# A change to a kernel

A Trainium2 kernel in raw Bass. Each change is traced through the code before it is run; then its result is given, and at the end why.

## The inputs

From the reference program:

~~~python
D_MODEL = 1024
BATCH = 1
SEQ = 128
DEPTH = 1
DEC_BATCH = 1
DEC_SEQ = 512
PAST_LEN = 128
GRID_W = 64
GLA_HEADS = 4
GLA_DK = D_MODEL // 16
GLA_DV = D_MODEL // 8
GLA_WIDTH = GLA_HEADS * GLA_DV
GATE_RANK = 16
GATE_NORM = 16.0
CHUNK = 64
POOL_WINDOWS = (2, 4, 8, 16)
POOL_GROUPS = 4
POOL_WIDTH = D_MODEL // 2
POOL_GC = POOL_WIDTH // POOL_GROUPS
MIX_WIDTH = GLA_WIDTH + POOL_WIDTH
N_EXPERTS = 16
CAPACITY_FACTOR = 2
D_FF_EXPERT = ((8 * D_MODEL // 3 + 127) // 128) * 128
SPLITS = (GLA_HEADS * GLA_DK, GLA_HEADS * GLA_DK, GLA_WIDTH, GLA_WIDTH, GATE_RANK, GATE_RANK, POOL_WIDTH)
IN_COLS = sum(SPLITS)
EPS = 1e-6
kernel_name = "hybrid_gla_pool_ecmoe_diffusion_step"
_drawn_inputs = setup_inputs
def setup_inputs(seed: int = 0) -> dict:
    key = jax.random.key(seed)
    ks = jax.random.split(key, 24)
    f32 = jnp.float32
    D = D_MODEL
    nrm = lambda k, shape, s: jax.random.normal(k, shape, f32) * s
    st_shape = (DEC_BATCH, DEPTH, GLA_HEADS, GLA_DK, GLA_DV)
    return {
        "x_prompt": nrm(ks[0], (BATCH, SEQ, D), 1.0),
        "x_sample": nrm(ks[1], (DEC_BATCH, DEC_SEQ, D), 1.0),
        "state_gla_fwd": nrm(ks[2], st_shape, 1.0),
        "state_gla_bwd": nrm(ks[3], st_shape, 1.0),
        "c": nrm(ks[4], (DEC_BATCH, D), 1.0),
        "c_ctx": nrm(ks[5], (D,), 1.0),
        "norm_mix_g": 1.0 + nrm(ks[6], (DEPTH, D), 0.02),
        "w_ada": nrm(ks[7], (DEPTH, D, 6 * D), 0.5 * D ** -0.5),
        "b_ada": nrm(ks[8], (DEPTH, 6 * D), 0.02),
        "w_in": nrm(ks[9], (DEPTH, D, IN_COLS), D ** -0.5),
        "w_a_up_f": nrm(ks[10], (DEPTH, GATE_RANK, GLA_HEADS * GLA_DK), GATE_RANK ** -0.5),
        "b_a_f": nrm(ks[11], (DEPTH, GLA_HEADS * GLA_DK), 0.1),
        "w_a_up_b": nrm(ks[12], (DEPTH, GATE_RANK, GLA_HEADS * GLA_DK), GATE_RANK ** -0.5),
        "b_a_b": nrm(ks[13], (DEPTH, GLA_HEADS * GLA_DK), 0.1),
        "gla_norm_g": 1.0 + nrm(ks[14], (DEPTH, GLA_DV), 0.02),
        "w_pool": nrm(ks[15], (DEPTH, POOL_GROUPS, POOL_GC, POOL_GC), POOL_GC ** -0.5),
        "pool_scale": 1.0 + nrm(ks[16], (DEPTH, POOL_WIDTH), 0.1),
        "w_out": nrm(ks[17], (DEPTH, MIX_WIDTH, D), MIX_WIDTH ** -0.5),
        "norm_ffn_g": 1.0 + nrm(ks[18], (DEPTH, D), 0.02),
        "w_router": nrm(ks[19], (DEPTH, D, N_EXPERTS), D ** -0.5),
        "w_e_gate": nrm(ks[20], (DEPTH, N_EXPERTS, D, D_FF_EXPERT), D ** -0.5),
        "w_e_up": nrm(ks[21], (DEPTH, N_EXPERTS, D, D_FF_EXPERT), D ** -0.5),
        "w_e_down": nrm(ks[22], (DEPTH, N_EXPERTS, D_FF_EXPERT, D), D_FF_EXPERT ** -0.5),
        "final_norm_g": 1.0 + nrm(ks[23], (D,), 0.02),
    }
def setup_inputs(seed=0):
    import zlib
    import numpy as np
    out = dict(_drawn_inputs(seed))
    spreads = {}
    factors = {'state_gla_fwd': 8.0,
     'state_gla_bwd': 8.0,
     'gla_norm_g': 8.0,
     'norm_ffn_g': 8.0,
     'final_norm_g': 2.905}
    for name, (base, spread) in spreads.items():
        noise = np.random.default_rng([zlib.crc32(name.encode()), seed]).standard_normal(out[name].shape)
        drawn = base * np.exp(spread * noise) if base else spread * noise
        out[name] = __import__('jax').numpy.asarray(drawn.astype(out[name].dtype))
    for name, factor in factors.items():
        out[name] = (out[name] * factor).astype(out[name].dtype)
    return out
~~~

## The kernel

This version passes the check below. Parts that the changes do not touch are left out, as marked.

~~~python
from contextlib import ExitStack
import concourse.bass as bass
from concourse import mybir
F32 = mybir.dt.float32
F32R = mybir.dt.float32r
U32 = mybir.dt.uint32
ALU = mybir.AluOpType
ACT = mybir.ActivationFunctionType
AX_X = mybir.AxisListType.X
P = 128
D = 1024
KD = D // P
L_LAT, L_CTX = 512, 128
T_LAT = L_LAT // P
TILES = T_LAT + 1
NTOK = L_LAT + L_CTX
LAT, CTX = 0, 1
# ... lines 18 to 27 left out
UNIT = 2048
RAW_SLOTS = 11
PRE_RING = 3
SPLIT = 3
# ... lines 32 to 36 left out
RING, EXP_UNIT = 12, 3 * D
EXP_UNITS = 24
ADA_FIRST = 4
ADA_BLOCKS = 6 * D // 512
ADA_ORDER = (0, 2, 1, 3)
PRE = [("ada", b, kh) for b in ADA_ORDER[2:] for kh in range(2)]
WIN_BLOCKS = (0, 512, 1568, 1024)
WIN0 = len(PRE) - 1
# ... lines 45 to 56 stand in the diff
NSPLIT = WIN_UNITS + 4
# ... lines 58 to 66 stand in the diff
    return n - WIN0 if n < ADA0 else WIN_UNITS + n - WOUT0 + 1
def pre_split(n):
    if n < ADA0:
        return (split_count(n) - 1) % SPLIT
    return n - WOUT0
# ... lines 72 to 78 stand in the diff
    order = []
    for ph in range(PHASES):
        order += [(kind, ph, q) for kind in ("gate", "up") for q in range(4)]
    return order + [("down", ph, q) for ph in range(PHASES) for q in range(4)]
BODY = expert_units()
assert len(BODY) == EXP_UNITS and EXP_UNITS % RING == 0
# ... lines 85 to 90 left out
def build(nc, x_prompt, x_sample, state_fwd, state_bwd, c, c_ctx, norm_mix_g, w_ada, b_ada, w_in,
# ... lines 92 to 95 left out
    with ctx:
        base = (nc.sbuf_base + 63) // 64 * 64
        KB = 1024
        RAW = base
        HT = RAW + PRE_RING * UNIT * 4
        ST = HT + 40 * KB
        SPL = RAW + RAW_SLOTS * UNIT * 4
        DR = SPL + 2 * SPLIT * UNIT * 4
        EX = DR + 40 * KB
        L0 = RAW + RING * EXP_UNIT * 4
        assert L0 == DR + 8 * KB
        def at(name, shape, dt, offset):
            return nc.alloc_sbuf_tensor_at(name, shape, dt, offset=offset)
        raw = at("raw", [P, RAW_SLOTS, UNIT], F32, RAW)
        ring = at("ring", [P, RING, EXP_UNIT], F32, RAW)
        w_hi = at("w_hi", [P, SPLIT, UNIT], F32R, SPL)
        w_lo = at("w_lo", [P, SPLIT, UNIT], F32R, SPL + SPLIT * UNIT * 4)
# ... lines 113 to 126 left out
        parts_of = keep("parts_of", [P, 2])
# ... lines 128 to 136 left out
        modrow_at = here[0]
        modrow = keep("modrow", [P, 2, 512])
# ... lines 139 to 148 left out
        gfc = at("gfc", [P, 256], F32, late + 10 * KB)
        x_all = at("x_all", [P, TILES, D], F32, ST)
        zaT = at("zaT", [4 * RANK + 1, NTOK], F32, ST + 20 * KB)
        vecs = at("vecs", [V_ROWS, P], F32, ST + 23 * KB)
        lt = at("lt", [P, TILES, 512], F32, ST)
        S = at("S", [P, 24, HP, DV], F32, ST)
# ... lines 155 to 160 stand in the diff
        w0_hi = at("w0_hi", [P, UNIT], F32R, DR)
        w0_lo = at("w0_lo", [P, UNIT], F32R, DR + 8 * KB)
        junk = at("junk", [P, D], F32, late + 8 * KB)
        hT = at("hT", [P, KD, NTOK], F32, DR + 20 * KB)
        proj = at("proj", [P, TILES, 4, 512], F32, DR)
        mix = at("mix", [P, TILES, 2, KD, P], F32R, DR)
# ... lines 167 to 175 left out
        pT = at("pT", [P, 4, NTOK], F32, HT + 30 * KB)
        ojunk = at("ojunk", [P, P], F32, EX + K_POOL * 4 + 2 * KB)
        mrows = at("mrows", [48, P], F32, EX + K_POOL * 4 + 2560)
        wtmp = at("wtmp", [P, 512], F32, EX + K_POOL * 4)
        xn2 = at("xn2", [P, TILES, D], F32, HT)
        xT = at("xT", [P, KD, P], F32, HT + 20 * KB)
# ... lines 182 to 189 stand in the diff
        hid = at("hid", [P, ROW_TILES, GCOLS], F32, L0 + 10368)
        hidT = at("hidT", [P, PHASES, ROW_TILES, DC, TOK], F32, L0 + 14592)
        yab = at("yab", [P, 512], F32, L0 + 23040)
        yc = at("yc", [P, 256], F32, L0 + 25088)
        ycw = at("ycw", [P, D], F32, L0 + 26 * KB)
# ... lines 195 to 226 left out
        psum = ctx.enter_context(nc.psum_tensor("bank", [P, 8, 512], F32))
        bank = [psum[:, n, :] for n in range(8)]
        def last_bank(t):
            b = (0, 2, 4, 6, 0)[t]
            return psum[:, b:b + 2, :].rearrange("p b n -> p (b n)")
        def hT_part(lo, k):
# ... lines 233 to 243 stand in the diff
        def mix_at(m):
            return (m + HEADS) % KD
        def o_bank(t, par):
            b = bank[(0, 1, 2)[t // 2] if par == 0 else (3, 4, 7)[t // 2]]
            return b[:, t % 2 * 256:t % 2 * 256 + 256].rearrange("p (h v) -> p h v", h=HP)
        xs_dram = nc.dram_tensor("xs_dram", (NTOK, D), F32).ap()
        xn2_dram = nc.dram_tensor("xn2_dram", (NTOK, D), F32).ap()
        acc_dram = nc.dram_tensor("acc_dram", (NTOK + TOK - CAP_CTX, D), F32).ap()
        rows_dram = nc.dram_tensor("rows_dram", (3, 2, D), F32).ap()
        def sem(name):
            return ctx.enter_context(nc.semaphore(name))
        vec_in, id_in, const_in, pos_in, w0_in = map(sem, ("vec_in", "id_in", "const_in", "pos_in", "w0_in"))
# ... lines 256 to 263 stand in the diff
        hi_done, lo_done, unit_used = map(sem, ("hi_done", "lo_done", "unit_used"))
        act_step, dve_step, pool_step = map(sem, ("act_step", "dve_step", "pool_step"))
        cleared, pool_turn = sem("cleared"), sem("pool_turn")
        padded = sem("padded")
        vecT_ps, vecT_sb, cond_set, parts_set = map(sem, ("vecT_ps", "vecT_sb", "cond_set", "parts_set"))
        x_pos, x_sq, x_rt, x_norm = map(sem, ("x_pos", "x_sq", "x_rt", "x_norm"))
        xT_act, xT_dve = map(sem, ("xT_act", "xT_dve"))
        mod_row, mod_ps, mod_done, gate_ps, gate_out, gate_in, gatef_sb = map(sem, ("mod_row", "mod_ps", "mod_done", "gate_ps", "gate_out", "gate_in", "gatef_sb"))
        xT_ps, hl_done, hc_done, h_hi, h_lo = map(sem, ("xT_ps", "hl_done", "hc_done", "h_hi", "h_lo"))
        wza_h, wza_l, za_ps, za_sb = map(sem, ("wza_h", "wza_l", "za_ps", "za_sb"))
        la_ps, la_abs, la_exp, la_min, la_ln, la_done = map(sem, ("la_ps", "la_abs", "la_exp", "la_min", "la_ln", "la_done"))
        win_ps, evac_act, evac_dve = map(sem, ("win_ps", "evac_act", "evac_dve"))
        g_s1, g_exp, g_kst, g_attn, g_kstT, g_mask, g_kcopy, g_kv, g_kvs = map(sem, (
            "g_s1", "g_exp", "g_kst", "g_attn", "g_kstT", "g_mask", "g_kcopy", "g_kv", "g_kvs"))
        scan_done, o_ps, o_sq, o_rt, o_n = map(sem, ("scan_done", "o_ps", "o_sq", "o_rt", "o_n"))
        p_ps, p_sb, m_ps, m_hi, m_lo = map(sem, ("p_ps", "p_sb", "m_ps", "m_hi", "m_lo"))
        wo_ps, wo_ev, x2_sq, x2_rt, x2_n = map(sem, ("wo_ps", "wo_ev", "x2_sq", "x2_rt", "x2_n"))
        xt_ps, xt_act, xt_dve, lg_ps, wrt_set, brow_ps, brow_set = map(sem, (
# ... lines 282 to 288 stand in the diff
        silu_done, hid_done, hT_done, y_done, gate_set = map(sem, ("silu_done", "hid_done", "hT_done", "y_done", "gate_set"))
        y_free = sem("y_free")
        f_sq, f_rt, f_done, f_add, own_ps, own_set = map(sem, ("f_sq", "f_rt", "f_done", "f_add", "own_ps", "own_set"))
        def rows(ap):
            return ap.rearrange("(k p) n -> p k n", p=P)
        def pre_source(n):
            kind, b, kh = PRE[n]
            if kind == "ada":
                w, c0 = w_ada[0], b * 512
            elif kind == "win":
                w, c0 = w_in[0], WIN_BLOCKS[b]
            else:
                w, c0 = w_out[0], b * 512
            return rows(w[kh * 512:(kh + 1) * 512, c0:c0 + 512])
# ... lines 303 to 306 left out
                return w_e_down[0, first:EXPERTS][e, cols, :].rearrange("(p c) n -> p c n", c=DC)[:, rows_, :]
            w = (w_e_up if kind == "up" else w_e_gate)[0, first:EXPERTS]
            return w[e, :, cols].rearrange("(p c) n -> p c n", c=CH)[:, rows_, :]
        def ring_unit(j):
            kind, _, q = BODY[j]
# ... lines 312 to 318 stand in the diff
            lo, hi = (0, L_LAT) if s == LAT else (L_LAT, NTOK)
            return dram[lo:hi, :].rearrange("(t p) d -> p t d", p=P)
        def mix_scale(m):
            return vecT[:, V_GGLA:V_GGLA + 1] if m < HEADS else vecT[:, V_PSC + m - HEADS:V_PSC + m - HEADS + 1]
        POOL_MIX, POOL_CTX = ((4, 5), (6, 2), (7, 7), (5, 1)), 4
# ... lines 324 to 326 left out
        def _(sp):
            def load(dst, src, done):
                sp.dma_start(dst, src).then_inc(done, 16)
            for row, v, n in ((V_C, c[0], KD), (V_CCTX, c_ctx, KD), (V_BADA, b_ada[0], 48), (V_GMIX, norm_mix_g[0], KD)):
                load(vecs[row:row + n, :], v.rearrange("(k p) -> k p", p=P), vec_in)
            for q in range(4):
                b, kh = ADA_ORDER[q // 2], q % 2
                load(ada_f[q].rearrange("p (k n) -> p k n", k=4), rows(w_ada[0, kh * 512:(kh + 1) * 512, b * 512:(b + 1) * 512]), ada_in[q])
            load(raw[:, W0_SLOT, :].rearrange("p (k n) -> p k n", k=4), rows(w_in[0, 0:512, WIN_BLOCKS[0]:WIN_BLOCKS[0] + 512]), w0_in)
            for n in range(NPRE):
                if n >= FRONT:
                    last = [q for q in range(n) if pre_slot(q) == pre_slot(n)]
                    if last and PRE[last[-1]][0] == "ada":
                        _, b, kh = PRE[last[-1]]
# ... lines 341 to 349 stand in the diff
                    for h in range(2):
                        sp.dma_start(gfab[64 * h:64 * h + 64, :], b_ada[0:1, 5 * D + 512 * h:5 * D + 512 * h + 512].broadcast_to([64, 512])).then_inc(gate_bias, 16)
                    for q in range(4):
                        sp.dma_start(gfc[32 * q:32 * q + 32, :], b_ada[0:1, 5 * D + 256 * q:5 * D + 256 * q + 256].broadcast_to([32, 256])).then_inc(gate_bias, 16)
                if n == FRONT - 1:
                    load(wza[:, :, :], rows(w_in[0, :, 1536:1568]), small_in)
                    load(wpool[:, :, :], w_pool[0].rearrange("g c d -> c g d"), small_in)
                    load(wrt[:, :, :], rows(w_router[0]), small_in)
                    load(const[:, P:K_COLS], consts[:, P:K_COLS], const_in)
            def expert_load(j, e, first):
                load(ring_unit(j), expert_source(e, first, *BODY[j]), ring_full[EXP_SLOTS[j % RING]])
            def fill(n):
# ... lines 362 to 382 stand in the diff
                else:
                    sp.wait_ge(unit_used, unit(j - RING, 0) + 1)
                expert_load(j, 0, 0)
            with sp.Fori(0, EXPERTS - 1) as i:
                for j in range(EXP_UNITS):
                    sp.wait_ge(unit_used, unit(j - RING + EXP_UNITS, i) + 1)
                    expert_load(j, i, 1)
            sp.wait_ge(unit_used, unit(RING + 1, EXPERTS - 1) + 1)
            sp.wait_ge(scattered, 32 * (EXPERTS - 1))
            for t in range(TILES):
                load(acc_sb[:, t, :], acc_dram[t * P:(t + 1) * P, :], tile_in[t])
            sp.dma_start(fin_g[:, :], final_norm_g.unsqueeze(0).broadcast_to([P, D])).then_inc(fin_in, 16)
            for t in range(TILES):
                sp.wait_ge(f_done, t + 1)
                dst = y_sample[0, t * P:(t + 1) * P, :] if t < T_LAT else y_prompt[0]
                load(dst, acc_sb[:, t, :], out_done)
            sp.wait_ge(out_done, 16 * TILES)
        @block.gpsimd
        def _(pool):
# ... lines 402 to 421 left out
            pool.wait_ge(mod_done, ADA_FIRST + 1)
            pool.dma_start(tile_rows(xs_dram, LAT), x_all[:, 0:T_LAT, :]).then_inc(xs_out, 16)
            pool.wait_ge(xs_out, 16)
            pool.wait_ge(la_done, TILES)
            for direction, st in ((0, state_fwd), (1, state_bwd)):
                t, ch = (0, 0) if direction == 0 else (T_LAT - 1, 1)
                slot = state_slot(t, ch, direction, True)
                for hp in range(HP):
                    pool.dma_start(S[:, slot, hp, :], st[0, 0, 2 * hp:2 * hp + 2].rearrange("a d v -> (a d) v")).then_inc(state_in, 16)
                slot = state_slot(T_LAT, 0 if direction == 0 else 1, direction, True)
                nc.gpsimd.memset(S[:, slot, :, :], 0.0).then_inc(cleared, 1)
            pool.wait_ge(scan_done, HP)
            for direction, out in ((0, out_fwd), (1, out_bwd)):
                slot = state_slot(T_LAT, 1 if direction == 0 else 0, direction, False)
                for hp in range(HP):
                    pool.dma_start(out[0, 0, 2 * hp:2 * hp + 2].rearrange("a d v -> (a d) v"), S[:, slot, hp, :]).then_inc(state_in, 16)
            pool.wait_ge(mod_row, ADA_BLOCKS - 1)
# ... lines 439 to 442 left out
            for st in range(2):
                pool.dma_start(gate_a[:, st, :], rows_dram[0, st:st + 1, :].broadcast_to([P, D])).then_inc(gate_in, 16)
            pool.wait_ge(o_ps, TILES)
            pool.wait_ge(state_in, 16 * 8)
            pool.dma_start(x2[:, 0:T_LAT, :], tile_rows(xs_dram, LAT)).then_inc(x_back, 16)
# ... lines 448 to 454 left out
            for t in range(TILES):
                tok = slice(t * P, (t + 1) * P)
                pool.wait_ge(wo_ev, 2 * t + 2)
                pool.dma_start(acc_dram[tok, :], x2[:, t, :]).then_inc(acc_out, 16)
                if t == 0:
                    pool.dma_start(acc_dram[NTOK:, :], x2[0:TOK - CAP_CTX, t, :]).then_inc(acc_out, 16)
                pool.wait_ge(x2_n, t + 1)
                pool.dma_start(xn2_dram[tok, :], xn2[:, t, :]).then_inc(xn2_out, 16)
            pool.wait_ge(xn2_out, 16 * TILES)
            def gather(t, idx):
# ... lines 465 to 471 stand in the diff
            pool.wait_ge(idx_sb, 2)
            gather(2, idxG[:, 2:3])
            pool.wait_ge(idx_sb, 4)
            nc.gpsimd.memset(ycw[:, :], 0.0).then_inc(padded, 1)
            step(nc.gpsimd.tensor_copy(idx_f[:, :], idxS[:, 2 * EXPERTS - 2:2 * EXPERTS]))
# ... lines 477 to 515 left out
        def _(act):
# ... lines 517 to 524 left out
            def high(u):
                act.wait_ge(raw_full[pre_slot(u)], 16 * (pre_loads(pre_slot(u), u) + 1))
                if pre_split(u) < SPLIT:
                    if slot_user(u) is not None:
                        act.wait_ge(unit_used, split_count(slot_user(u)))
# ... lines 530 to 532 left out
                hi = w_hi[:, pre_split(u), :] if pre_split(u) < SPLIT else w_hix[:, :]
                nc.scalar.copy(hi, raw[:, pre_slot(u), :]).then_inc(hi_done, 1)
# ... lines 535 to 543 left out
            nc.scalar.copy(vecT[:, :], bank[7][:, 0:V_ROWS]).then_inc(vecT_sb, 1)
# ... lines 545 to 553 left out
            def turned(t):
                act.wait_ge(xT_ps, 2 * t + 1)
                nc.scalar.copy(hT[:, 0:4, t * P:(t + 1) * P], bank[2 * (t % 2)][:, :].rearrange("p (k n) -> p k n", k=4)).then_inc(xT_act, 1)
            def mod_rows(b):
                q = place_of(b)
                act.wait_ge(ada_used, ada_count(b, 1))
                if q >= 2:
                    act.wait_ge(mod_ps, q - 1)
                nc.scalar.copy(modrow[:, q % 2, :], ada_bank(b)[:, :]).then_inc(mod_row, 1)
            def high_row(k):
                act.wait_ge(hl_done, k + 1)
                act.wait_ge(hc_done, k + 1)
                nc.scalar.copy(hT_part(0, k), hT[:, k, :]).then_inc(h_hi, 1)
# ... lines 567 to 572 left out
            mod_rows(0)
# ... lines 574 to 576 left out
            nc.scalar.copy(w0_hi[:, :], raw[:, W0_SLOT, :]).then_inc(w0_h, 1)
            mod_rows(2)
# ... lines 579 to 583 left out
            nc.scalar.copy(wza_hi[:, :, 0:2 * RANK], wza[:, :, :]).then_inc(wza_h, 1)
            nc.scalar.copy(wza_both[:, :, 0:2 * RANK], wza[:, :, :]).then_inc(wza_h, 1)
            mod_rows(1)
            high(WIN0 + 1)
            mod_rows(3)
# ... lines 589 to 592 left out
            for b in range(4):
# ... lines 594 to 606 left out
                for t in range(TILES) if b == 3 else range(0, TILES, 2):
                    if t < TILES - 1:
                        act.wait_ge(win_ps, (TILES - 1) * b + t + 1)
                    else:
                        act.wait_ge(unit_used, split_count(WIN0 + 2 * b + 1))
# ... lines 612 to 622 left out
            for t in range(TILES):
# ... lines 624 to 628 left out
                nc.scalar.copy(kst[:, t % 2], bank[6][:, :].rearrange("p (c t) -> p c t", c=4)).then_inc(g_kcopy, 1)
                mod_rows(ADA_FIRST + t)
# ... lines 631 to 633 left out
                for ch in range(2):
                    act.wait_ge(g_kv, 2 * t + ch + 1)
                    kv = bank[7 - ch][:, :].rearrange("p (a h v) -> p a h v", a=2, h=HP)
                    for direction in range(2):
                        slot = state_slot(t, ch, direction, False)
                        nc.scalar.copy(S[:, slot], kv[:, direction]).then_inc(g_kvs, 1)
                if t == TILES - 1:
                    mod_rows(9)
                    high(WOUT0)
            for t in range(TILES):
                act.wait_ge(p_ps, t + 1)
                nc.scalar.copy(pT[:, :, t * P:(t + 1) * P], bank[5 + t % 2][:, :].rearrange("p (g t) -> p g t", g=4)).then_inc(p_sb, 1)
# ... lines 646 to 657 left out
                    for h in range(HEADS):
                        nc.scalar.activation(ojunk[:, :], o_bank(t, h % 2)[:, h // 2, :], ACT.Square,
                                             accum_out=ss[:, t * HEADS + h:t * HEADS + h + 1]).then_inc(o_sq, 1)
                        act.wait_ge(o_sq, t * HEADS + h + 1)
                cols = slice(tiles[0] * HEADS, tiles[-1] * HEADS + HEADS)
                nc.scalar.activation(rstd[:, cols], ss[:, cols], ACT.Sqrt, bias=eps[:, :], scale=1.0 / DV).then_inc(o_rt, 1)
# ... lines 664 to 669 stand in the diff
            o_squares((2, 3))
            o_squares((4,))
            mix_high(HEAD_MIX, HEAD_CTX, HEADS + 1)
            high(WOUT0 + 3)
            def square_row(t):
                act.wait_ge(wo_ev, 2 * t + 2)
# ... lines 676 to 678 left out
            def turned_row(t, q):
# ... lines 680 to 682 left out
                nc.scalar.copy(xT[:, 4 * q:4 * q + 4, :], bank[4 + q][:, :].rearrange("p (k n) -> p k n", k=4)).then_inc(xt_act, 1)
# ... lines 684 to 692 left out
            turned_row(T_LAT - 1, 0)
            exps(T_LAT - 1)
            nc.scalar.activation(rstd[:, TILES:TILES + 1], eps[:, :], ACT.Sqrt).then_inc(primed, 1)
            square_row(T_LAT)
            act.wait_ge(x2_rc, 1)
            nc.scalar.activation(xn2[:, T_LAT, :], x2[:, T_LAT, :], ACT.Copy, scale=rstd[:, T_LAT:TILES]).then_inc(x2_n, 1)
# ... lines 699 to 713 stand in the diff
                    silu(ph, i)
            nc.scalar.activation(rstd[:, TILES:TILES + 1], eps[:, :], ACT.Sqrt).then_inc(f_sq, 1)
            act.wait_ge(f_sq, 1)
            for t in range(TILES):
                if t < T_LAT:
                    act.wait_ge(f_add, t + 1)
# ... lines 720 to 726 left out
        def _(dve):
# ... lines 728 to 737 left out
            def low(u):
                dve.wait_ge(hi_done, split_count(u))
                hi, lo = (w_hi[:, pre_split(u), :], w_lo[:, pre_split(u), :]) if pre_split(u) < SPLIT else (w_hix[:, :], w_lox[:, :])
                nc.vector.tensor_tensor(lo, raw[:, pre_slot(u), :], hi, ALU.subtract).then_inc(lo_done, 1)
# ... lines 742 to 754 left out
            def mod_columns(b):
                at_ = place_of(b)
                dve.wait_ge(mod_ps, at_ + 1)
                if at_ >= 1:
                    dve.wait_ge(mod_done, at_ + (b >= ADA_FIRST))
                q = turn_bank(b)[:, :].rearrange("p (q j r) -> p q r j", q=4, j=4)[:, :, 0:2, :]
                bias = vecT[:, V_BADA + 4 * b:V_BADA + 4 * b + 4].unsqueeze(2).broadcast_to([P, 4, 2])
# ... lines 762 to 764 left out
            nc.vector.tensor_copy(pos_sel[:, :, :], ident[0:8, 0:8].unsqueeze(2).broadcast_to([8, 8, GRID_W])).then_inc(pos_set, 1)
            nc.vector.reduce_sum(parts_of[:, :], ident.rearrange("p (j r) -> p r j", j=4)[:, 0:2, :], AX_X).then_inc(parts_set, 1)
            def scale_rows(half):
                ks = slice(4 * half, 4 * half + 4)
                dve.wait_ge(mod_done, 2 * half + 2)
                gm = vecT[:, V_GMIX + 4 * half:V_GMIX + 4 * half + 4].unsqueeze(2).broadcast_to([P, 4, 2])
# ... lines 771 to 774 left out
                else:
                    dve.wait_ge(mod_done, ADA_FIRST + 1)
            def modulated(k):
                for s, lo, hi, done in ((LAT, 0, L_LAT, hl_done), (CTX, L_LAT, NTOK, hc_done)):
# ... lines 779 to 798 left out
            nc.vector.tensor_tensor(w0_lo[:, :], raw[:, W0_SLOT, :], w0_hi[:, :], ALU.subtract).then_inc(w0_l, 1)
# ... lines 800 to 848 left out
            def gla_decays(t):
# ... lines 850 to 865 left out
                for a in range(2):
                    ins = nc.vector.tensor_tensor(kss[:, a].rearrange("p h (c t) -> p (h c) t", c=2),
                                                  kis[:, a].rearrange("p h (c t) -> p (h c) t", c=2),
                                                  dec[:, t, a].rearrange("p h c -> p (h c)").unsqueeze(2).broadcast_to([P, 4, CHUNK]), ALU.mult)
# ... lines 870 to 873 left out
            def scores(t):
                dve.wait_ge(g_attn, t + 1)
                masks = const[:, K_TRIF:K_TRIF + 2 * P].rearrange("p (a t) -> p a t", a=2).unsqueeze(2).broadcast_to([P, 2, HP, P])
# ... lines 877 to 899 left out
            for t in range(TILES):
                if t + 1 < TILES:
                    gla_decays(t + 1)
                if t >= 1:
                    mod_columns(ADA_FIRST + t - 1)
# ... lines 905 to 913 left out
            mod_columns(ADA_FIRST + TILES - 1)
            mod_columns(9)
            gf = vecT[:, V_GFFN:V_GFFN + KD].unsqueeze(2).broadcast_to([P, KD, 2])
            dve.wait_ge(mod_done, ADA_SPLIT + 1)
            nc.vector.scalar_tensor_tensor(out=scaleF[:, :, :], in0=modT[:, 32:40, :], scalar=1.0, in1=gf, op0=ALU.add, op1=ALU.mult).then_inc(mod_done, 1)
            low(WOUT0)
            dve.wait_ge(g_kvs, 4 * TILES)
            chunks = [(t, ch) for t in range(T_LAT) for ch in range(2)]
            for b in reversed(chunks[2:]):
# ... lines 923 to 926 left out
                elif b == (T_LAT - 1, 0):
# ... lines 928 to 941 left out
            def o_norm(tiles, pair):
# ... lines 943 to 945 left out
                for t in tiles:
                    dve.wait_ge(evac_act, 9 + t + 1)
                    for par in range(2):
                        r = rstd[:, t * HEADS:(t + 1) * HEADS].rearrange("p (h q) -> p h q", q=2)[:, :, par].unsqueeze(2).broadcast_to([P, HP, DV])
# ... lines 950 to 953 left out
            low(WOUT0 + 1)
            low(WOUT0 + 2)
# ... lines 956 to 958 left out
            dve.wait_ge(mod_done, ADA_SPLIT + 2)
            for st in (LAT, CTX):
                nc.vector.tensor_tensor(wrtS[:, st], wrt[:, :, :], scaleF[:, :, st].unsqueeze(2).broadcast_to([P, KD, EXPERTS]), ALU.mult).then_inc(wrt_set, 1)
            low(WOUT0 + 3)
# ... lines 963 to 966 left out
            def residual(t, half):
                cols = slice(half * 512, half * 512 + 512)
                if t < T_LAT:
                    dve.wait_ge(wo_ps, 2 * t + half + 1)
                else:
                    dve.wait_ge(unit_used, split_count(WOUT0 + 2 * half + 1))
                step(nc.vector.tensor_tensor(wtmp[:, :], bank[2 * (t % 2) + half][:, :], gate_a[:, CTX if t == T_LAT else LAT, cols], ALU.mult))
                nc.vector.tensor_tensor(x2[:, t, cols], x2[:, t, cols], wtmp[:, :], ALU.add).then_inc(wo_ev, 1)
                dve.wait_ge(wo_ev, 2 * t + half + 1)
# ... lines 976 to 1017 left out
            for r in range(CAP_LAT // 8):
# ... lines 1019 to 1021 left out
                if r == 2:
                    dve.wait_ge(x2_rt, TILES)
                    nc.vector.reciprocal(rstd[:, T_LAT:TILES], rstd[:, T_LAT:TILES]).then_inc(x2_rc, 1)
# ... lines 1025 to 1028 left out
            def slot_rows(out, slots, n, q, scalar, add):
                return nc.vector.scalar_tensor_tensor(out=out, in0=slots.unsqueeze(1).broadcast_to([EXPERTS, q, n]), scalar=scalar,
                                                      in1=qtab[:, 0:q].unsqueeze(2).broadcast_to([EXPERTS, q, n]), op0=ALU.mult, op1=add)
# ... lines 1032 to 1050 left out
            nc.vector.tensor_copy(rowsW[:, 0, :].rearrange("e (h s) -> e h s", h=2), gv[:, 0:CAP_LAT].unsqueeze(1).broadcast_to([EXPERTS, 2, CAP_LAT])).then_inc(topk, 1)
            nc.vector.tensor_copy(quarters(rowsW[:, 1, :])[:, :, 0:CAP_CTX], gv[:, CAP_LAT:SLOTS].unsqueeze(1).broadcast_to([EXPERTS, 4, CAP_CTX])).then_inc(topk, 1)
# ... lines 1053 to 1062 left out
            def rows_in(i, first):
                if not first:
                    dve.wait_ge(unit_used, unit(15, i) - EXP_UNITS + 1)
                for t in range(ROW_TILES):
                    dve.wait_ge(xg_in[t], 16 * i + 16)
                    nc.vector.transpose(xe[:, t], xg[:, t, :].rearrange("p (r c) -> p c r", c=CH)).then_inc(xe_t, 1)
                    st = LAT if t < 2 else CTX
                    dve.wait_ge(xe_t, 3 * i + t + 1)
                    nc.vector.tensor_tensor(xe[:, t], xe[:, t], mtab[:, 2 + st, :].unsqueeze(2).broadcast_to([P, CH, TOK]), ALU.mult).then_inc(xe_m, 1)
                    dve.wait_ge(xe_m, 3 * i + t + 1)
                    nc.vector.tensor_tensor(xe[:, t], xe[:, t], mtab[:, st, :].unsqueeze(2).broadcast_to([P, CH, TOK]), ALU.add).then_inc(xe_done, 1)
            def activated(ph, i):
                dve.wait_ge(silu_done, 2 * i + ph + 2)
                dve.wait_ge(unit_used, unit(8 * ph + 7, i) + 1)
# ... lines 1077 to 1081 left out
            def weigh(i, last):
                dve.wait_ge(unit_used, unit(EXP_UNITS - 1, i) + 1)
# ... lines 1084 to 1103 left out
            dve.wait_ge(gate_bias, 96)
# ... lines 1105 to 1134 left out
        def _(pe):
# ... lines 1136 to 1139 left out
            def split_ready(u):
                pe.wait_ge(hi_done, split_count(u))
                pe.wait_ge(lo_done, split_count(u))
            def parts(u, k):
                if pre_split(u) == SPLIT:
                    return [w[:, :].rearrange("p (k n) -> p k n", k=k) for w in (w_hix, w_lox)]
                a = pre_split(u)
# ... lines 1147 to 1155 left out
            def spread(out, w, kh):
                for k in range(4):
                    last = nc.tensor.matmul(out[32 * k:32 * k + 32, :], cond[:, 4 * kh + k, :], w[:, k, :], start=kh == 0, stop=kh == 1)
                return last
            def ada(b, kh):
                p = place_of(b)
                if kh == 0:
                    if b >= ADA_FIRST:
                        pe.wait_ge(mod_done, b)
                    elif p >= 2:
                        pe.wait_ge(mod_row, p - 1)
                    elif p == 1:
                        pe.wait_ge(x_row, 2)
                if p < 2:
                    pe.wait_ge(ada_in[2 * p + kh], 16)
                    w = ada_f[2 * p + kh]
# ... lines 1172 to 1178 stand in the diff
                pe.wait_ge(mod_row, p + 1)
                if 1 <= p < ADA_FIRST:
                    pe.wait_ge(mod_done, p)
                for j in range(4):
                    last = nc.tensor.transpose(turn_bank(b)[:, j * P:(j + 1) * P], modrow[:, p % 2, j * P:(j + 1) * P], ident)
                last.then_inc(mod_ps, 1)
# ... lines 1185 to 1197 left out
            ada(0, 0)
            ada(0, 1)
            turn_tile(0)
            ada(2, 0)
# ... lines 1202 to 1204 left out
            ada(2, 1)
# ... lines 1206 to 1209 left out
            def decay_rows(kk):
                if kk == 0:
                    pe.wait_ge(wza_h, 2)
                    pe.wait_ge(wza_l, 1)
                    pe.wait_ge(mod_row, ADA_FIRST)
# ... lines 1215 to 1227 left out
            def first_block(kk, wh, wl):
                pe.wait_ge(h_hi, kk + 1)
                pe.wait_ge(h_lo, kk + 1)
                for t in range(TILES):
                    tok = slice(t * P, (t + 1) * P)
                    last = product(bank[t][:, :], hT_part(0, kk)[:, tok], hT_part(1, kk)[:, tok], wh[:, kk % 4, :], wl[:, kk % 4, :], kk == 0, kk == KD - 1)
                    if kk == KD - 1:
                        last.then_inc(win_ps if t < TILES - 1 else unit_used, 1)
# ... lines 1236 to 1240 left out
            ada(1, 0)
            ada(1, 1)
            ada(3, 0)
            ada(3, 1)
# ... lines 1245 to 1254 left out
            for b in range(1, 4):
                for kh in range(2):
# ... lines 1257 to 1259 left out
                    for t in range(TILES):
# ... lines 1261 to 1269 left out
                        if t == TILES - 1:
                            last.then_inc(unit_used, 1)
                        elif kh == 1:
# ... lines 1273 to 1319 left out
            for t in range(TILES):
# ... lines 1321 to 1323 left out
                for kh in range(2):
                    ada(ADA_FIRST + t, kh)
                gla_3(t)
                if t == TILES - 1:
                    for kh in range(2):
                        ada(9, kh)
                ada_turn(ADA_FIRST + t)
            pe.wait_ge(g_mask, TILES)
            pe.wait_ge(g_kvs, 4 * TILES)
            for t in range(TILES):
                if t >= 2:
                    pe.wait_ge(p_sb, t - 1)
                for g in range(4):
                    last = nc.tensor.matmul(bank[5 + t % 2][:, g * P:(g + 1) * P], proj[:, t, 2, g * P:(g + 1) * P],
                                            pool_mat(g, CTX if t == T_LAT else LAT), start=True, stop=True)
# ... lines 1339 to 1341 left out
            pe.wait_ge(mod_done, ADA_FIRST + TILES + 2)
# ... lines 1343 to 1348 left out
            pe.wait_ge(mod_done, ADA_SPLIT + 2)
            nc.tensor.transpose(bank[6][0:48, 0:P], modT[:, 16:40, :].rearrange("p k s -> p (k s)"), ident).then_inc(mod_ps, 1)
            def o_rows(t):
                for hp in range(HP):
# ... lines 1353 to 1355 left out
                    for a in range(2):
                        for ch in range(2):
                            tok = slice(ch * CHUNK, (ch + 1) * CHUNK)
                            for par in range(2):
                                r = slice(par * DK, par * DK + DK)
# ... lines 1361 to 1367 stand in the diff
            o_rows(2)
            o_rows(3)
            o_rows(4)
            def mixed(t, half, kh, ks):
                u = WOUT0 + 2 * half + kh
# ... lines 1373 to 1376 left out
                if t >= 2 and start and ks[0] == 0:
                    pe.wait_ge(wo_ev, 2 * (t - 2) + half + 1)
# ... lines 1379 to 1383 left out
                if ks[-1] == 3:
                    if t == TILES - 1:
                        last.then_inc(unit_used, 1)
                    elif not start:
                        last.then_inc(wo_ps, 1)
# ... lines 1389 to 1399 left out
            def logits(t):
                st = CTX if t == T_LAT else LAT
# ... lines 1402 to 1405 left out
                    pe.wait_ge(xt_act, t + 1)
                    pe.wait_ge(xt_dve, t + 1)
                else:
                    pe.wait_ge(xt_act, t + 2)
                out = bank[7][:, t * EXPERTS:(t + 1) * EXPERTS]
# ... lines 1411 to 1424 stand in the diff
            mixed(0, 0, 1, every)
            pe.wait_ge(o_n, T_LAT)
            for m, b in HEAD_MIX:
                if b == 7:
                    pe.wait_ge(o_n, TILES)
# ... lines 1430 to 1437 left out
            pe.wait_ge(mod_done, ADA_SPLIT + 1)
# ... lines 1439 to 1454 left out
            logits(T_LAT - 1)
            mixed(T_LAT, 0, 1, range(2, 4))
            pe.wait_ge(r_pr, T_LAT)
            for t in range(T_LAT):
                last = nc.tensor.transpose(bank[6][0:EXPERTS, t * P:(t + 1) * P], pr[:, t, :], ident)
# ... lines 1460 to 1471 stand in the diff
                return nc.tensor.transpose(out, table, ident[0:EXPERTS, 0:EXPERTS])
            pe.wait_ge(topk, 2)
            for t in range(2):
                last = turn_table(bank[4][:, t * EXPERTS:(t + 1) * EXPERTS], rowsG[:, t, :])
            last.then_inc(idx_ps, 1)
            pe.wait_ge(topk, 4)
            turn_table(bank[1][:, 0:EXPERTS], rowsG[:, 2, :]).then_inc(idx_ps, 1)
            pe.wait_ge(topk, 10)
            for a, table in enumerate((rowsS, rowsW)):
                for t in range(2):
# ... lines 1482 to 1495 stand in the diff
            def into(j, t):
                kind, ph, q = BODY[j]
                w = ring_unit(j)
                b = t if kind == "gate" else ROW_TILES + t
                for n, c in enumerate(parts_in(kind, q)):
# ... lines 1501 to 1503 left out
            def down(j, i):
# ... lines 1505 to 1514 left out
                last.then_inc(unit_used, 1)
            def expert(i, first):
                if first:
                    for t in range(ROW_TILES):
                        pe.wait_ge(xe_done, t + 1)
                        for j in range(4):
# ... lines 1521 to 1523 left out
                            if t == ROW_TILES - 1:
                                last.then_inc(unit_used, 1)
                    pe.wait_ge(idx_sb, 4)
                for j, (kind, ph, q) in enumerate(BODY):
                    if first and j < 4:
                        continue
                    if q == 0:
                        if kind == "gate":
                            pe.wait_ge(silu_done, 2 * i + ph + 1)
                        elif kind == "up":
# ... lines 1534 to 1546 left out
                    last.then_inc(unit_used, 1)
# ... lines 1548 to 1567 left out
_INS = ["x_prompt", "x_sample", "state_gla_fwd", "state_gla_bwd", "c", "c_ctx", "norm_mix_g", "w_ada", "b_ada", "w_in",
# ... lines 1569 to 1571 left out
def shape_constants():
# ... lines 1573 to 1579 left out
    for g, w in enumerate(POOLS):
        for s, seg in ((LAT, GRID_W), (CTX, L_CTX)):
# ... lines 1582 to 1609 left out
~~~

## The check

Each version is built for the chip and then run in the instruction-level simulator with its race detector on. The run must end, and the outputs must be finite and agree with the reference within bounds. A version can fail by a data race, a semaphore race, a deadlock, NaN or inf, wrong values, a read of memory that it has not written, or a refusal by the build. The simulator fills memory that was never written with NaN and refuses most reads of bytes that still belong to an earlier tile.

## Change 1, to the kernel above

~~~diff
--- before.py
+++ after.py
@@ -45,12 +45,14 @@
 PRE += [("win", b, kh) for b in range(4) for kh in range(2)][1:]
 ADA0 = len(PRE)
 ADA_SPLIT = ADA_BLOCKS - 2
-PRE += [("ada", b, kh) for b in range(ADA_FIRST, ADA_SPLIT) for kh in range(2)]
+PRE += [("ada", b, kh) for b in range(ADA_FIRST, ADA_BLOCKS) for kh in range(2)]
 WOUT0 = len(PRE)
 PRE += [("wout", b, kh) for b in range(2) for kh in range(2)]
 NPRE = len(PRE)
 FRONT_SLOTS = (0, 1, 6, 7)
 FRONT = len(FRONT_SLOTS)
+SPLIT_SLOTS = (3, 4, 5, 8, 9, 10)
+LATE_PLACES = (0, 1, 2, 3, 4, 5, 0, 1, 2, 4, 5, 1, 2)
 POS_BANKS = (4, 6, 2, 3)
 W0_SLOT = 2
 WIN_UNITS = 7
@@ -58,9 +60,15 @@
 def place_of(b):
     return ADA_ORDER.index(b) if b < ADA_FIRST else b
 def pre_slot(n):
-    return FRONT_SLOTS[n] if n < FRONT else (n - FRONT) % PRE_RING
+    if n < FRONT:
+        return FRONT_SLOTS[n]
+    if ADA0 + PRE_RING <= n < WOUT0:
+        return SPLIT_SLOTS[LATE_PLACES[n - ADA0 - PRE_RING]]
+    return (n - (FRONT if n < WOUT0 else WOUT0 - (ADA0 - FRONT))) % PRE_RING
 def pre_loads(slot, n):
     return sum(pre_slot(q) == slot for q in range(n))
+def split_user(slot):
+    return [n for n in range(ADA0) if PRE[n][0] == "win" and pre_split(n) == SPLIT_SLOTS.index(slot) % SPLIT][-1]
 def pre_last(slot):
     return [q for q in range(NPRE) if pre_slot(q) == slot][-1]
 def split_count(n):
@@ -72,7 +80,7 @@
 def slot_user(n):
     users = [q for q in range(n) if PRE[q][0] != "ada" and pre_split(q) == pre_split(n)]
     return users[-1] if users else None
-EXP_SLOTS = (0, 1, 8, 9, 10, 4, 7, 5, 6, 2, 3, 11)
+EXP_SLOTS = (0, 1, 8, 9, 10, 11, 4, 7, 5, 6, 2, 3)
 V_C, V_CCTX, V_BADA, V_GMIX, V_GFFN, V_GGLA, V_PSC, V_ROWS = 0, 8, 16, 64, 72, 80, 81, 85
 K_ID, K_TRIF, K_TRIB, K_POOL, K_COLS = 0, 128, 256, 384, 384 + 8 * 128
 def expert_units():
@@ -155,6 +163,7 @@
         x2 = at("x2", [P, TILES, D], F32, ST)
         xn = at("xn", [P, TILES, D], F32, DR)
         ada_f = [at(f"ada_f{q}", [P, UNIT], F32, SPL + (q % 2 * SPLIT + q // 2) * UNIT * 4) for q in range(4)]
+        ada_l = [at(f"ada_l{q}", [P, UNIT], F32, SPL + q * UNIT * 4) for q in range(2 * SPLIT)]
         pos_col = at("pos_col", [P, 512], F32, SPL + 40 * KB)
         pos_row = at("pos_row", [8, 512], F32, SPL + 42 * KB)
         pos_sel = at("pos_sel", [8, 8, GRID_W], F32, SPL + 44 * KB)
@@ -182,8 +191,6 @@
         w_hix = at("w_hix", [P, UNIT], F32R, HT + 24 * KB)
         w_lox = at("w_lox", [P, UNIT], F32R, HT + 32 * KB)
         wrtS = at("wrtS", [P, 2, KD, EXPERTS], F32, wza_at)
-        ada_raw = at("ada_raw", [P, 4, UNIT], F32, DR)
-        gate_row = at("gate_row", [P, 2, 512], F32, modrow_at)
         xg = at("xg", [P, ROW_TILES, 256], F32, L0)
         xe = at("xe", [P, ROW_TILES, CH, TOK], F32, L0 + 3 * KB)
         sg = at("sg", [P, ROW_TILES, GCOLS], F32, L0 + 6144)
@@ -233,11 +240,16 @@
             return hT_split[:, k // 4, lo, k % 4, :]
         def ada_unit(b):
             return b - 1 if b < ADA_FIRST else ADA0 + 2 * (b - ADA_FIRST)
+        def pre_place(n):
+            slot = pre_slot(n)
+            return ada_l[SPLIT_SLOTS.index(slot)] if slot in SPLIT_SLOTS else raw[:, slot, :]
         def ada_count(b, kh):
             return 2 * place_of(b) + kh + 1
         def ada_bank(b):
             if b < ADA_FIRST:
                 return bank[5 + place_of(b) % 2]
+            if b >= ADA_SPLIT:
+                return bank[3 if b == ADA_SPLIT else 0]
             return bank[1 + 2 * (b % 2)]
         def turn_bank(b):
             return bank[7] if b < ADA_FIRST else ada_bank(b)
@@ -256,8 +268,8 @@
         pos_set, pos_ps, x_row, ada_used, scaled, w0_h, w0_l = map(sem, ("pos_set", "pos_ps", "x_row", "ada_used", "scaled", "w0_h", "w0_l"))
         tile_in = [sem(f"tile_in{t}") for t in range(TILES)]
         small_in, up_in, state_in, xs_out, x_back, fin_in = map(sem, ("small_in", "up_in", "state_in", "xs_out", "x_back", "fin_in"))
-        raw_full = {n: sem(f"raw_full{n}") for n in sorted({pre_slot(n) for n in range(NPRE)})}
-        ring_full = [sem(f"ring_full{n}") for n in range(RING)]
+        raw_full = [sem(f"raw_full{n}") for n in range(RING)]
+        ring_full = raw_full
         xg_in = [sem(f"xg_in{t}") for t in range(ROW_TILES)]
         acc_out, xn2_out, scattered, out_done, mod_in, q_set = map(sem, (
             "acc_out", "xn2_out", "scattered", "out_done", "mod_in", "q_set"))
@@ -282,7 +294,7 @@
             "xt_ps", "xt_act", "xt_dve", "lg_ps", "wrt_set", "brow_ps", "brow_set"))
         r_sub, r_exp, r_pr, r_prT = map(sem, ("r_sub", "r_exp", "r_pr", "r_prT"))
         ada_in = [sem(f"ada_in{q}") for q in range(4)]
-        gate_bias, grow_ps, grow_sb, x2_rc = map(sem, ("gate_bias", "grow_ps", "grow_sb", "x2_rc"))
+        gate_bias, x2_rc = map(sem, ("gate_bias", "x2_rc"))
         primed = sem("primed")
         topk, idx_ps, idx_sb = map(sem, ("topk", "idx_ps", "idx_sb"))
         xe_t, xe_m, xe_done = map(sem, ("xe_t", "xe_m", "xe_done"))
@@ -312,7 +324,7 @@
             n, w = len(parts_in(kind, q)), D if kind == "down" else PHASE
             return ring[:, EXP_SLOTS[j % RING], 0:n * w].rearrange("p (c n) -> p c n", c=n)
         def ring_need(j, i):
-            return 16 * (j // RING + 1) + i * (16 * (EXP_UNITS // RING))
+            return 16 * (pre_loads(EXP_SLOTS[j % RING], NPRE) + j // RING + 1) + i * (16 * (EXP_UNITS // RING))
         def unit(j, i):
             return NSPLIT + j + i * EXP_UNITS
         def tile_rows(dram, s):
@@ -341,9 +353,11 @@
                         sp.wait_ge(ada_used, ada_count(b, kh))
                     elif last:
                         sp.wait_ge(lo_done, split_count(last[-1]))
+                    elif pre_slot(n) in SPLIT_SLOTS:
+                        sp.wait_ge(unit_used, split_count(split_user(pre_slot(n))))
                     else:
                         sp.wait_ge(w0_l, 1)
-                load(raw[:, pre_slot(n), :].rearrange("p (k n) -> p k n", k=4), pre_source(n),
+                load(pre_place(n).rearrange("p (k n) -> p k n", k=4), pre_source(n),
                      raw_full[pre_slot(n)])
                 if n == WOUT0:
                     sp.wait_ge(g_s1, TILES)
@@ -362,21 +376,14 @@
                 if n < 2:
                     sp.wait_ge(lo_done, split_count(max(pre_last(n), pre_last(n + 1))))
                 elif n == 2:
-                    sp.wait_ge(wo_ps, 2 * T_LAT)
-                    for q in range(4):
-                        b, kh = divmod(q, 2)
-                        c0 = (ADA_SPLIT + b) * 512
-                        load(ada_raw[:, (q + 2) % 4, :].rearrange("p (k n) -> p k n", k=4), rows(w_ada[0, kh * 512:(kh + 1) * 512, c0:c0 + 512]), ada_in[q])
                     sp.wait_ge(unit_used, NSPLIT)
-                elif n == 7:
+                elif n == 8:
                     sp.wait_ge(x2_n, TILES)
                     sp.wait_ge(acc_out, 16 * (TILES + 1))
-                elif n == 9:
+                elif n == 10:
                     sp.wait_ge(xn2_out, 16 * TILES)
                     sp.wait_ge(xt_ps, 2 * TILES)
                     sp.wait_ge(lg_ps, TILES)
-                elif n == 11:
-                    sp.wait_ge(grow_ps, 2)
             for j in range(EXP_UNITS):
                 if j < RING:
                     fill(j)
@@ -465,7 +472,7 @@
                 nc.gpsimd.indirect_dma_start(
                     out=xg[:, t, :], out_offset=None, in_=xn2_dram.rearrange("t (q n) -> (t q) n", q=4),
                     in_offset=bass.IndirectOffsetOnAxis(ap=idx, axis=0)).then_inc(xg_in[t], 16)
-            pool.wait_ge(grow_ps, 2)
+            pool.wait_ge(unit_used, NSPLIT)
             pool.wait_ge(idx_sb, 1)
             gather(0, idxG[:, 0:1])
             gather(1, idxG[:, 1:2])
@@ -664,6 +671,8 @@
             mix_high(POOL_MIX, POOL_CTX, 0)
             act.wait_ge(mod_ps, ADA_BLOCKS - 1)
             nc.scalar.copy(mrows[:, :], bank[6][0:48, 0:P]).then_inc(mod_row, 1)
+            mod_rows(ADA_SPLIT)
+            mod_rows(ADA_SPLIT + 1)
             o_squares((0, 1))
             high(WOUT0 + 1)
             high(WOUT0 + 2)
@@ -699,15 +708,10 @@
             turned_row(T_LAT, 0)
             turned_row(T_LAT, 1)
             exps(T_LAT)
-            def gate_rows(h):
-                act.wait_ge(grow_ps, h + 1)
-                nc.scalar.copy(gate_row[:, h, :], bank[2 + h][:, :]).then_inc(grow_sb, 1)
             def silu(ph, i):
                 act.wait_ge(unit_used, unit(8 * ph + 3, i) + 1)
                 act.wait_ge(hid_done, 2 * i + ph + 1)
                 nc.scalar.activation(sg[:, :, :], psum[:, 0:ROW_TILES, 0:GCOLS], ACT.Silu).then_inc(silu_done, 1)
-            for h in range(2):
-                gate_rows(h)
             act.sem_inc(silu_done, 1)
             with act.Fori(0, EXPERTS) as i:
                 for ph in range(PHASES):
@@ -1172,7 +1176,7 @@
                 else:
                     n = ada_unit(b) + kh
                     pe.wait_ge(raw_full[pre_slot(n)], 16 * (pre_loads(pre_slot(n), n) + 1))
-                    w = raw[:, pre_slot(n), :]
+                    w = pre_place(n)
                 spread(ada_bank(b), w.rearrange("p (k n) -> p k n", k=4), kh).then_inc(ada_used, 1)
             def ada_turn(b):
                 p = place_of(b)
@@ -1361,7 +1365,11 @@
                                 last = nc.tensor.matmul(o_bank(t, par)[tok, hp, :], qdec[r, t, 2 * a + hp, tok],
                                                         S[r, state_slot(t, ch, a, True), hp, :], start=False, stop=a == 1)
                 last.then_inc(o_ps, 1)
+            for b in range(ADA_SPLIT, ADA_BLOCKS):
+                for kh in range(2):
+                    ada(b, kh)
             pe.wait_ge(scan_done, HP)
+            pe.wait_ge(mod_row, ADA_BLOCKS + 1)
             o_rows(0)
             o_rows(1)
             pe.wait_ge(m_lo, 2 * HEADS)
@@ -1411,14 +1419,6 @@
                 for k in range(KD):
                     nc.tensor.matmul(out, xT[:, k, :], wrtS[:, st, k, :], start=k == 0, stop=False)
                 nc.tensor.matmul(out, ident[0:2, st:st + 1].broadcast_to([2, P]), brow[:, :], start=False, stop=True).then_inc(lg_ps, 1)
-            def gate_rows(b, kh):
-                pe.wait_ge(ada_in[2 * b + kh], 32)
-                if kh == 0:
-                    pe.wait_ge(wo_ev, 2 * (T_LAT - 1) + b + 1)
-                w = ada_raw[:, (2 * b + kh + 2) % 4, :].rearrange("p (k n) -> p k n", k=4)
-                last = spread(bank[2 + b], w, kh)
-                if kh == 1:
-                    last.then_inc(grow_ps, 1)
             every = range(4)
             pe.wait_ge(o_n, 2)
             pe.wait_ge(m_hi, 2 * HEADS)
@@ -1460,12 +1460,8 @@
             last.then_inc(r_prT, 1)
             mixed(T_LAT, 1, 0, every)
             mixed(T_LAT, 1, 1, every)
-            gate_rows(0, 0)
-            gate_rows(0, 1)
             turn_row(T_LAT)
-            gate_rows(1, 0)
             logits(T_LAT)
-            gate_rows(1, 1)
             pe.wait_ge(r_pr, TILES)
             nc.tensor.transpose(bank[7][0:EXPERTS, P:2 * P], pr[:, T_LAT, :], ident).then_inc(r_prT, 1)
             def turn_table(out, table):
@@ -1482,14 +1478,13 @@
                     k = 1 + 2 * a + t
                     last = turn_table(bank[5][:, k * EXPERTS:(k + 1) * EXPERTS], table[:, t, :])
             last.then_inc(idx_ps, 1)
-            pe.wait_ge(grow_sb, 2)
             pe.wait_ge(parts_set, 1)
             for h in range(2):
-                last = nc.tensor.matmul(bank[6][64 * h:64 * h + 64, :], parts_of[:, LAT:LAT + 1].broadcast_to([P, 64]), gate_row[:, h, :], start=True, stop=True)
+                last = nc.tensor.matmul(bank[6][64 * h:64 * h + 64, :], parts_of[:, LAT:LAT + 1].broadcast_to([P, 64]), modrow[:, h, :], start=True, stop=True)
             last.then_inc(gate_ps, 1)
             for q in range(4):
                 last = nc.tensor.matmul(bank[7][32 * q:32 * q + 32, 0:256], parts_of[:, CTX:CTX + 1].broadcast_to([P, 32]),
-                                        gate_row[:, q // 2, q % 2 * 256:q % 2 * 256 + 256], start=True, stop=True)
+                                        modrow[:, q // 2, q % 2 * 256:q % 2 * 256 + 256], start=True, stop=True)
             last.then_inc(gate_ps, 1)
             def loaded(j, i):
                 pe.wait_ge(ring_full[EXP_SLOTS[j % RING]], ring_need(j, i))
~~~

### Trace

1. Diff hunks, in order.
- PRE gains ada blocks 10 and 11. SPLIT_SLOTS and LATE_PLACES are new, pre_slot is remapped, split_user is new.
- EXP_SLOTS is permuted.
- ada_l views are laid over SPL. ada_raw and gate_row are removed.
- pre_place is new, and ada_bank gives banks 3 and 0 for blocks 10 and 11.
- ring_full becomes raw_full (12 semaphores). grow_ps and grow_sb are dropped, and ring_need gains an offset.
- SP: new wait branch and destination, ada_raw loads removed, fill indices moved to 8 and 10.
- Pool: grow_ps wait becomes unit_used.
- ACT: mod_rows(10) and (11) added, gate_rows removed.
- PE: ada(10) and (11) moved before o_rows(0), a mod_row wait added, gate_rows removed, the gate matmuls read modrow.

2. Indices. PRE holds ada 0..3, win 4..10, ada 11..26, so ADA0=11, WOUT0=27, NPRE=31. LATE_PLACES must cover 14..26, which is 13 entries, and it has 13. Slots for n=14..26: 3,4,5,8,9,10,3,4,5,9,10,4,5. For n=4..13: 0,1,2,0,1,2,0,1,2,0. For n=27..30, (n-20)%3 gives 1,2,0,1. split_count(27..30)=8..11 and NSPLIT=11, as before.

3. Does the first load into a split place overwrite live w_hi or w_lo? ada_l[q] is at SPL+8K*q: q=0..2 equals w_hi, q=3..5 equals w_lo. The last win users of splits 0, 1, 2 are n=10, 8, 9. SP waits unit_used 7, 5, 6 for them, and PE increments after the last tile's products. Closed by `sp.wait_ge(unit_used, split_count(split_user(pre_slot(n))))`. Whether a GLA temporary sits in SPL is in left-out lines.

4. Reloads. n=20 waits for n=14 (block 5, kh 1): ada_used 12. n=23 waits for 18: 16. n=25 waits for 21: 19. n=26 waits for 22: 20. n=27 (slot 1) waits for 11: 9. n=30 waits lo_done 8. Each follows the reader of the previous contents, and each semaphore's earlier wait passed before the new load. n=26 needs block 9's matmuls, which PE issues in the last GLA trip without needing w_out, so no cycle appears.

5. Does the w_out split overwrite an unread ada unit? high(27) writes place 0 (last unit n=20, count 18) after mod_rows(9), which waits ada_used 20. Its w_lo is place 3 (n=17). high(28) and high(29) write places 1 and 2 (n=25, 26), their lows places 4 and 5 (n=23, 24). On ACT they follow `mod_rows(ADA_SPLIT + 1)`, which waits ada_used 24, and DVE follows hi_done. Ordered.

6. Are banks 3 and 0 free when ada(10) starts? PE has passed g_mask 5, g_kvs 20 and mod_done 12. The last comes from scaleF on DVE, after mod_columns(9) read bank 3 and after the DVE GLA loop. The pool mix uses banks 5, 2, 7, 1 by POOL_MIX and 4 by POOL_CTX; mrows uses 6. Banks 0 and 3 are outside that set, so ACT and DVE evacuations meet other banks. The exact pool matmul lines are left out.

7. Do o_rows(0) collide with the new ACT copies? mod_row counts 10 for blocks 0..9, 11 for mrows, 12 and 13 for the new ones. PE waits `ADA_BLOCKS + 1` = 13 before o_rows(0). ACT reaches those copies after mix_high(POOL), whose inputs PE issued earlier, and needs ada_used 22 and 24, issued before that wait. No deadlock. Pool's wait for 11 is still met by the mrows copy, since one engine makes all the increments.

8. modrow reuse. mod_rows(10) writes half 0 after mod_ps 9, half 1 after mod_ps 10, so the transposes of blocks 8 and 9 have read them; ACT already waited 11. No printed later line writes modrow. The gate matmuls read halves h=0,1, blocks 10 and 11, in the same partial-sum layout that spread gave gate_row, also F32. The mod_row 13 wait on PE covers the read. `modrow_at` survives; another alias in left-out lines cannot be ruled out.

9. What did the removed grow_sb wait also cover? It implied that ACT finished exps(T_LAT) before the gate matmuls. PE still waits r_pr TILES, and topk 10 follows the DVE reads of the transposed probabilities in banks 6 and 7. Turned rows in banks 4 and 5 are covered by xt_act and xt_dve before the logits. Banks 2 and 3 now have no late use. Covered.

10. Shared semaphores. Slot 0 has pre loads 0,4,7,10,13,29, six; slot 1 has 1,5,8,11,27,30, six. ring_need adds 16 times the same count. Fill 0 and fill 1 wait lo_done 11 and the rest follow unit_used 11, so every preload wait has passed before a ring increment. Slot 11 has zero preloads and index 11 exists in the list of 12. Second-round loads wait for the first round's unit. No ambiguous increment.

11. Ring memory. Slot 11 is RAW+132K..144K, the last 4K of SPL and DR+0..8K. It is now j=5, after unit_used 11, when mix and w_lo are fully read. Slots 4 and 7 (48..60K, 84..96K) hold w_hix, w_lox and the start of SPL, also read by then. Slot 5, first over x2 at 64K, is n=8, where x2_n and acc_out are waited. Slot 2, over xn2, is n=10 with xn2_out, xt_ps and lg_ps. The final acc_sb wait uses units 12 and 13, whose slots 0 and 1 are unchanged.

12. Pool's gather into xg at DR+8K formerly followed the ada_raw reads. Those are gone, and mix there is released by unit_used 11. The old ada_raw filled DR..DR+32K at that time, so nothing else lived there. ycw at DR+34K is cleared later still.

13. Weighing: index arithmetic, counts and bank choice agree. The riskiest new access is PE's write of bank 0 and bank 3 before o_rows(0), closed afterwards by `pe.wait_ge(mod_row, ADA_BLOCKS + 1)` and beforehand by mod_done 12. The residual risk lies in left-out aliases of SPL or modrow. The version is expected to pass.

Verdict before the run: it passes the check (chance of passing: 82 in 100).

### Result

The version passed the check. It also gave the right result on a Trainium2 chip.

## Why change 1 passed

A near version read memory that it had not written, or went out of bounds:

~~~text
RuntimeError: Attempt to read data for sbuf tensor gate_row_121 (id: 78) accessed memory that's potentially conflicting with
  - modrow_68 (line 116, 
~~~

From that version to this one:

~~~diff
--- before.py
+++ after.py
@@ -192,5 +192,4 @@
         w_lox = at("w_lox", [P, UNIT], F32R, HT + 32 * KB)
         wrtS = at("wrtS", [P, 2, KD, EXPERTS], F32, wza_at)
-        gate_row = at("gate_row", [P, 2, 512], F32, modrow_at)
         xg = at("xg", [P, ROW_TILES, 256], F32, L0)
         xe = at("xe", [P, ROW_TILES, CH, TOK], F32, L0 + 3 * KB)
@@ -1482,9 +1481,9 @@
             pe.wait_ge(parts_set, 1)
             for h in range(2):
-                last = nc.tensor.matmul(bank[6][64 * h:64 * h + 64, :], parts_of[:, LAT:LAT + 1].broadcast_to([P, 64]), gate_row[:, h, :], start=True, stop=True)
+                last = nc.tensor.matmul(bank[6][64 * h:64 * h + 64, :], parts_of[:, LAT:LAT + 1].broadcast_to([P, 64]), modrow[:, h, :], start=True, stop=True)
             last.then_inc(gate_ps, 1)
             for q in range(4):
                 last = nc.tensor.matmul(bank[7][32 * q:32 * q + 32, 0:256], parts_of[:, CTX:CTX + 1].broadcast_to([P, 32]),
-                                        gate_row[:, q // 2, q % 2 * 256:q % 2 * 256 + 256], start=True, stop=True)
+                                        modrow[:, q // 2, q % 2 * 256:q % 2 * 256 + 256], start=True, stop=True)
             last.then_inc(gate_ps, 1)
             def loaded(j, i):
~~~

The delicate place is the gate row. `gate_rows` on ACT used to copy it into `gate_row`, a tensor laid over `modrow` at `modrow_at`. Now `mod_rows(ADA_SPLIT)` and `mod_rows(ADA_SPLIT + 1)` write it into `modrow[:, q % 2, :]`, halves 0 and 1.

The near version still declared `gate_row` at `modrow_at`, and its two gate matmuls read `gate_row[:, h, :]` and `gate_row[:, q // 2, ...]`. Its message says that a read for `gate_row_121` touched memory potentially conflicting with `modrow_68`. The bytes were the intended ones, under the wrong name. The rule comes from the check's text and the message: most reads of bytes that still belong to another tensor are refused.

This version deletes the alias and reads `modrow[:, h, :]`, the name that the ACT copies write.

Order is kept by `pe.wait_ge(mod_row, ADA_BLOCKS + 1)`. The count is 10 for blocks 0 to 9, 11 for `mrows`, and 13 after the two new copies. The same wait protects banks 3 and 0, which `ada_bank` gives to blocks 10 and 11 and which `o_bank` gives to tiles 0 and 1. That dropping this wait would fail is not run.

The trace in hindsight. Step 8 decided the gate-row question: it paired the `mod_rows` writes with the `modrow` reads, though it never stated the simulator's naming rule. Steps 6 and 7 closed the bank reuse; their counts 12, 11 and 13 recount correctly.

Step 9 is false in "Banks 2 and 3 now have no late use": in the expert loop `into` takes `b = t` or `ROW_TILES + t`, and `last_bank(1)` is `psum[:, 2:4, :]`. Step 11 is inexact on `w_lox`: it covers 56K to 64K, so slot 4 holds only its first 4K and slot 5 (60K to 72K) the rest. Slot 5 is filled at n=8, also after the `unit_used` wait, so the conclusion stands.

Steps 3, 6, 7, 8 and 9 leaned partly on left-out lines: temporaries in SPL, the pool matmuls, the inputs of `mix_high`, further aliases of `modrow`, and the readers behind topk 10. The pass found no fault there in simulation, and the chip run gave the right result.

To carry over. When a change moves the writer of a buffer that has two overlapping tensor names, check that every later read uses the name that was written, as well as that a semaphore orders it.
